# A change to a kernel

A Trainium2 kernel in raw Bass. Each change is traced through the code before it is run; then its result is given, and at the end why.

## The inputs

From the reference program:

~~~python
D_MODEL = 1024
BATCH = 1
SEQ = 256
DEPTH = 2
HEAD_DIM = 64
MIX_WIDTH = D_MODEL
N_HEADS_A = (MIX_WIDTH // 2) // (2 * HEAD_DIM)
DV_A = 2 * HEAD_DIM
N_HEADS_B = (MIX_WIDTH // 2) // HEAD_DIM
DILATED_PATTERNS = ((128, 1), (512, 4), (2048, 16))
N_HEADS_C = (MIX_WIDTH // 2) // HEAD_DIM
MOBA_BLOCK = 256
MOBA_TOPK = 3
MOBA_Q_CHUNK = 16
N_HEADS_D = (MIX_WIDTH // 2) // HEAD_DIM
FORGET_BIAS_INIT = 4.0
Q_BLOCK = 128
NUM_BUCKETS = 32
MAX_DISTANCE = 128
N_BIAS_HEADS = max(N_HEADS_A + N_HEADS_B, N_HEADS_C)
D_FF = -(-8 * D_MODEL // (3 * 256)) * 256
LN_EPS = 1e-5
DEEPNORM_ALPHA = (2 * DEPTH) ** 0.25
DEEPNORM_BETA = (8 * DEPTH) ** -0.25
ATTN_SCALE = HEAD_DIM ** -0.5
AB_SIZES = [N_HEADS_A * 2 * HEAD_DIM, N_HEADS_A * 2 * HEAD_DIM, N_HEADS_A * DV_A,
            N_HEADS_B * HEAD_DIM, N_HEADS_B * HEAD_DIM, N_HEADS_B * HEAD_DIM]
CD_SIZES = [N_HEADS_C * HEAD_DIM] * 3 + [N_HEADS_D * HEAD_DIM] * 3 + [N_HEADS_D]
IN_AB = sum(AB_SIZES)
def setup_inputs(seed=0):
    out = dict(first_inputs(seed))
    for name, value in second_inputs(seed + 1).items():
        if name != "x":
            out[name + "_2"] = value
    return out
def setup_inputs(seed=0):
    import zlib
    import numpy as np
    out = dict(_drawn_inputs(seed))
    spreads = {}
    factors = {'b_ada': 2.987,
     'diff_subln_g': 8.0,
     'forget_b': 24.696,
     'ssd_conv_b_2': 3.359,
     's5_a_re_2': 64.0,
     's5_b_re_2': 2.892,
     's5_b_im_2': 2.887,
     's5_c_re_2': 2.883,
     's5_c_im_2': 2.886,
     's5_b_glu_2': 8.0,
     'attn_q_norm_2': 8.0,
     'attn_k_norm_2': 8.0,
     'attn_rel_bias_2': 8.0,
     'pool_scale_2': 3.12}
    for name, (base, spread) in spreads.items():
        noise = np.random.default_rng([zlib.crc32(name.encode()), seed]).standard_normal(out[name].shape)
        drawn = base * np.exp(spread * noise) if base else spread * noise
        out[name] = jnp.asarray(drawn.astype(out[name].dtype))
    for name, factor in factors.items():
        out[name] = (out[name] * factor).astype(out[name].dtype)
    return out
~~~

## The kernel

This version passes the check below. Parts that the changes do not touch are left out, as marked.

~~~python
from contextlib import ExitStack
import numpy as np
import concourse.bass as bass
from concourse import mybir
F32 = mybir.dt.float32
F32R = mybir.dt.float32r
BF16 = mybir.dt.bfloat16
ACT = mybir.ActivationFunctionType
ALU = mybir.AluOpType
AX = mybir.AxisListType
P = 128
T = 256
TT = T // P
D = 1024
KC = D // P
# ... lines 16 to 30 left out
START, _n = {}, 0
for _name, _count in _PHASES:
    START[_name] = _n
    _n += _count
UNITS = _n
# ... lines 36 to 41 stand in the diff
    0, 16, 32, 48, 56, 88, 92, 96, 100, 104, 105, 106)
NCOL = 107
# ... lines 44 to 58 left out
    add = np.stack([causal] * 4 + [dilated] * 8 + [causal] * 8).astype(np.float32)
# ... lines 60 to 65 left out
def build_program(nc, a, out):
    ctx = ExitStack()
    with ctx:
        def sb(name, shape, dt=F32):
            return ctx.enter_context(nc.sbuf_tensor("s_" + name, shape, dt))
        def sem(name):
            return ctx.enter_context(nc.semaphore(name))
        bank = [ctx.enter_context(nc.psum_tensor(f"bank{i}", [P, 512], F32)) for i in range(8)]
# ... lines 74 to 78 left out
        hH = sb("hH", [P, KC, T], F32R)
        hL = sb("hL", [P, KC, T], F32R)
        mix = sb("mix", [P, 10368])
# ... lines 82 to 84 left out
        ident = sb("ident", [P, P])
        ones = sb("ones", [P, P])
        zeros = sb("zeros", [P, 640], BF16)
        cols = sb("cols", [P, NCOL])
        colC = sb("colC", [P, 48])
        adaC = sb("adaC", [P, 2, 32])
        flip = sb("flip", [P, P])
        lower = sb("lower", [P, P])
        upper = sb("upper", [P, P])
        silc = sb("silc", [P, KC])
        wsmall = sb("wsmall", [P, 2, KC, 8])
# ... lines 96 to 101 stand in the diff
            v = region[:, at:at + size]
# ... lines 103 to 116 left out
        lnv = carve(mix, 1024, 2, D)
# ... lines 118 to 121 left out
        raw_full = [sem(f"raw_full{i}") for i in range(RING)]
        ada_full = [sem(f"ada_full{i}") for i in range(2)]
        hi_ready, lo_ready, unit_used = sem("hi_ready"), sem("lo_ready"), sem("unit_used")
        proj_evac = sem("proj_evac")
        ada_step = [sem(f"ada_step{i}") for i in range(2)]
        ada_mm = [sem(f"ada_mm{i}") for i in range(2)]
# ... lines 128 to 134 stand in the diff
            sem(s) for s in ("s_ready", "s_max", "p_ready", "pT_ready", "pT_copied", "o_ready", "o_done"))
        var_ready, std_ready, ln_loaded, ln_used = (sem(s) for s in ("var_ready", "std_ready", "ln_loaded", "ln_used"))
        v_step, a_step, g_step, p_step = sem("v_step"), sem("a_step"), sem("g_step"), sem("p_step")
        setup_in, toep_out, toep_in, out_done = (sem(s) for s in ("setup_in", "toep_out", "toep_in", "out_done"))
        events = {}
        def ev(name):
            if name not in events:
                events[name] = sem("e_" + name)
            return events[name]
# ... lines 144 to 177 left out
        ones_col = ones[:, 0:1]
# ... lines 179 to 182 left out
        mv = carve(small, 56, 2, 2)
        std = carve(small, 60, 2)
        rstd = carve(small, 62, 2)
# ... lines 186 to 188 left out
        eps_ln = small[:, 136:137]
# ... lines 190 to 196 left out
        SET = 6144
# ... lines 198 to 200 left out
        addc = mix[0:20, SET + 640:SET + 1024]
        table = mix[0:NUM_BUCKETS, SET + 1024:SET + 1044]
        relrow = mix[0:8, SET + 1044:SET + 1301]
# ... lines 204 to 210 stand in the diff
        uT = carve(mix, 5144, 4, T)
        xsn = carve(mix, 6168, TT, 512)
        xdt = carve(mix, 7192, TT, 512)
# ... lines 214 to 236 left out
        def head_bcast(h):
            return ident[0:8, h:h + 1].to_broadcast([8, P])
        TRD, n_groups = {}, 0
# ... lines 240 to 249 stand in the diff
            pe.wait_ge(ev("dt_cum"), 1)
            for tt in range(TT):
                for i, src in enumerate((cumT, dtT)):
                    at = 16 * tt + 8 * i
# ... lines 254 to 260 left out
            for g in range(2):
                B, C = xbcT[:, 4 + g, :], xbcT[:, 6 + g, :]
                mm(bank[3 + g][:, 0:T], B[:, 0:P], C, start=True, stop=True)
                mm(bank[3 + g][:, T:T + P], B[:, P:T], C[:, P:T], start=True, stop=True).then_inc(ev("g_mm"), 1)
# ... lines 265 to 300 left out
            for o in range(4):
                if o >= 2:
                    pe.wait_ge(ev("sig_done"), o - 1)
# ... lines 304 to 310 stand in the diff
                A(xs, xs, ACT.Silu).then_inc(ev("xbc_silu"), 1)
            A(zn, zn, ACT.Silu).then_inc(ev("z_silu"), 1)
            act_e.wait_ge(ev("dtc_ready"), 1)
            act_e.wait_ge(ev("xs_tr"), 1)
            A(xsn[:, 0, :], bank[0][:], ACT.Copy)
            A(xsn[:, 1, :], bank[1][:], ACT.Copy).then_inc(ev("xsn_ready"), 1)
            act_e.wait_ge(ev("g_mm"), 2)
            A(G[:, 0, :], bank[3][:, 0:384], ACT.Copy)
            A(G[:, 1, :], bank[4][:, 0:384], ACT.Copy).then_inc(ev("g_ready"), 1)
            for h in range(8):
                act_e.wait_ge(ev("arg_done"), h + 1)
# ... lines 322 to 329 stand in the diff
            for o in range(4):
                act_e.wait_ge(ev("glu_mm"), o + 1)
                A(sig[:, o, :], bank[o % 2][:, 0:T], ACT.Sigmoid, bias=cols[:, C_GLUB + o:C_GLUB + o + 1])\
                    .then_inc(ev("sig_done"), 1)
            upper_part("o_even", 2)
            upper_part("o_even", 3)
        def even_dve(dve, step, split_py, transposed, lower_part):
            TTn, TS, STT = dve.tensor_tensor, dve.tensor_scalar, dve.scalar_tensor_tensor
# ... lines 338 to 340 left out
            STT(sp8[0], sp8[1], -1.0, sp8[1], ALU.mult, ALU.min).then_inc(ev("dt_abs"), 1)
# ... lines 342 to 398 left out
            for tt in range(TT):
                y = nat[:, tt, 0:512].rearrange("p (g d) -> p g d", g=2)
# ... lines 401 to 407 stand in the diff
                    .then_inc(ev("s5_y"), 1)
# ... lines 409 to 437 left out
        def odd_pe(pe, mm, transposed, attention):
            pe.wait_ge(proj_evac, PROJ["odd"] + 8 + EVAC0)
            for i, src in enumerate((qn, kn)):
                pe.wait_ge(ev("qk_norm"), i + 1)
                for c in range(4):
                    b = bank[2 * i + c // 2]
                    for tt in range(TT):
                        at = (c % 2) * T + tt * P
# ... lines 446 to 450 left out
            transposed("o_odd", nat, 4)
            pe.wait_ge(ev("pool_in"), 16)
            pe.wait_ge(ev("pooled"), 4)
# ... lines 454 to 460 stand in the diff
            for b in range(2):
                last = A(qT[:, 2 * b:2 * b + 2, :], bank[b][:].rearrange("p (c t) -> p c t", c=2), ACT.Copy,
# ... lines 463 to 470 stand in the diff
                         scale=cols[:, C_PSCALE + g:C_PSCALE + g + 1])
                if g % 2:
                    last.then_inc(t32_ready, 1)
            upper_part("o_odd", 2)
            upper_part("o_odd", 3)
        def odd_dve(dve, step, split_py, transposed, lower_part, attention):
            TTn, TS = dve.tensor_tensor, dve.tensor_scalar
# ... lines 478 to 496 left out
            dve.wait_ge(ev("band_mask"), 1)
# ... lines 498 to 504 stand in the diff
        pooled = [pool_s[0][:, 0, :], pool_s[1][:, 1, :], pool_s[2][:, 2, :], pool_s[0][:, 3, :]]
        def pooling(pool, step):
            pool.wait_ge(proj_evac, PROJ["odd"] + 8 + EVAC0)
            src, at = uTo, 0
# ... lines 509 to 513 left out
            for g, (w, z) in enumerate(zip(POOL_WINDOWS, pooled)):
                step(pool.tensor_scalar(z[:, 16:T], z[:, 16:T], 1.0 / w, None, ALU.mult))
                step(pool.tensor_tensor(z[:, 0:16], z[:, 0:16], poolc[:, 16 * g:16 * g + 16], ALU.mult))
                pool.tensor_tensor(z, z, uTo[:, g, :], ALU.subtract).then_inc(ev("pooled"), 1)
# ... lines 518 to 569 left out
        def _(pool):
            step = Chain(pool, g_step)
            def load(dst, src, s=setup_in):
                pool.dma_start(dst, src).then_inc(s, 16)
# ... lines 574 to 679 left out
        def _(act_e):
            step = Chain(act_e, a_step)
            A = act_e.activation
            def split(slot, n, turn):
# ... lines 684 to 686 left out
                act_e.wait_ge(unit_used, n + (USED0 - RING + 1))
                A(wH[:, slot, :], raw[:, slot, :], ACT.Copy).then_inc(hi_ready, 1)
            def split_py(n):
                split(n % RING, n, n // RING + 1)
            def ada_evac(slot, cnt, gdst=None, cdst=None, b=None):
                act_e.wait_ge(ada_mm[slot], cnt + 2)
                if gdst is not None:
                    A(gdst, bank[7][:], ACT.Copy, bias=1.0).then_inc(ada_out[slot], 1)
# ... lines 695 to 705 stand in the diff
                    with act_e.Fori(0, 2) as j:
                        it = m * 2 + j
                        for u in range(3):
                            n = n0 + u
                            act_e.wait_ge(unit_used, it * 3 + (n + USED0 + 1))
                            src = bank[4 + u][:].rearrange("p (a t) -> p a t", a=2)
                            if u == 0:
                                A(qT[:, bass.ds(it * 2, 2), :], src, ACT.Copy, scale=ATTN_SCALE).then_inc(proj_evac, 1)
                            elif u == 1:
                                A(kT[:, bass.ds(it * 2, 2), :], src, ACT.Copy).then_inc(proj_evac, 1)
                            else:
                                A(v[:, :, bass.ds(it * UC, UC)], src, ACT.Copy).then_inc(proj_evac, 1)
# ... lines 718 to 729 left out
            def attention(name):
# ... lines 731 to 747 left out
            def ffn(name, with_ada=False):
# ... lines 749 to 758 left out
                act_e.wait_ge(unit_used, n0 + USED0 + 2)
                hidden(0)
                split_py(n0 + 4)
                def body(i):
                    n = i * 3 + (n0 - 1)
                    s, turn = n0 + 2, i + ((n0 + 2) // RING + 1)
                    act_e.wait_ge(unit_used, n + (USED0 + 1))
# ... lines 766 to 770 left out
                if with_ada:
                    with act_e.Fori(0, 2) as m:
                        with act_e.Fori(0, 4) as j:
                            b = m * 4 + j
                            body(b + 1)
                            ada_evac(1, b + 6, cdst=adaC[:, 1, bass.ds(b * 4, 4)], b=7)
# ... lines 777 to 783 stand in the diff
                    src = mv[:, tt, 1:2] if scale is None else xss[:, tt:tt + 1]
                    A(std[:, tt:tt + 1], src, ACT.Sqrt, bias=eps, scale=scale or 1.0).then_inc(std_ready, 1)
            def load(dst, src):
                act_e.dma_start(dst, src).then_inc(ev("rows_in"), 16)
            act_e.dma_start(ident[:], a["k_ident"]).then_inc(ev("first_in"), 16)
# ... lines 789 to 795 left out
            for at, src in ((C_QN, a["attn_q_norm_2"]), (C_KN, a["attn_k_norm_2"])):
                load(rows[at:at + 1, 0:HD], src)
# ... lines 798 to 803 stand in the diff
            for b in range(4):
                ada_evac(b % 2, b // 2, cdst=adaC[:, 0, 4 * b:4 * b + 4])
# ... lines 806 to 812 left out
            A(small[0:8, 175:176], a8[:, 2:3], ACT.Exp).then_inc(ev("s5_dt"), 1)
            act_e.wait_ge(ev("s5_angle"), 1)
            step(A(s5c[:, 4, :], s5c[:, 7, :], ACT.Exp))
            A(s5c[:, 9, :], s5c[:, 8, :], ACT.Sin, scale=0.5).then_inc(ev("s5_sin"), 1)
            A(s5c[:, 1, :], s5c[:, 8, :], ACT.Sin).then_inc(ev("s5_sin"), 1)
            flipped("ab")
            e = 0
# ... lines 820 to 825 stand in the diff
                qkv(p, l)
                attention(p)
# ... lines 828 to 848 stand in the diff
                    act_e.wait_ge(ev("s5_tr"), 1)
                    A(RB[:, 0], bank[4][:].rearrange("p (m n) -> p m n", m=4), ACT.Copy)
# ... lines 851 to 857 stand in the diff
                    A(sp8[0], sp8[0], ACT.Ln, bias=1.0).then_inc(ev("dt_ln"), 1)
                for u in range(8):
                    n, k = START[p] + u, PROJ[p] + u
                    act_e.wait_ge(unit_used, n + USED0 + 1)
                    src = bank[4 + k % 3][:].rearrange("p (a t) -> p a t", a=2)
                    if l == 0:
                        dst = (zn[:, :, 256 * u:256 * u + 256] if u < 2 else
                               xpad[:, 2 * u - 4:2 * u - 2, 3:259] if u < 6 else uT[:, 2 * u - 12:2 * u - 10, :])
                    else:
                        dst = (qn, kn, v)[u // 2][:, :, 256 * (u % 2):256 * (u % 2) + 256] if u < 6 else \
                            uTo[:, 2 * u - 12:2 * u - 10, :]
# ... lines 869 to 881 stand in the diff
        def _(dve):
            step = Chain(dve, v_step)
            TTn, TS, STT = dve.tensor_tensor, dve.tensor_scalar, dve.scalar_tensor_tensor
            def split(slot, n):
# ... lines 886 to 888 left out
                TTn(wL[:, slot, :], raw[:, slot, :], wH[:, slot, :].bitcast(F32), ALU.subtract).then_inc(lo_ready, 1)
            def split_py(n):
                split(n % RING, n)
# ... lines 892 to 901 left out
            def lower_part(r, g):
# ... lines 903 to 910 stand in the diff
                    dve.wait_ge(tr_done, base + g + 1)
                    for c in (2 * g, 2 * g + 1):
                        src, dst = bank[4 + g][:, (c % 2) * T:(c % 2) * T + T], t32[:, c, :]
                        sc = scale(c) if scale else None
                        if offset:
                            last = TS(dst, src, sc, offset(c), ALU.mult, ALU.add)
                        elif sc is not None:
                            last = TS(dst, src, sc, None, ALU.mult)
                        else:
                            last = dve.tensor_copy(dst, src)
                    last.then_inc(t32_ready, 1)
                    if g:
                        lower_part(r, g - 1)
                lower_part(r, groups - 1)
# ... lines 925 to 935 left out
            def attention(name):
                g0, heads = HEAD0[name], HEADS[name]
                nfox = [0]
                def maxima(i):
# ... lines 940 to 955 left out
                    for tt, (lo, hi, bb) in enumerate(((0, 128, b0), (128, 384, b1))):
                        last = dve.tensor_tensor_reduce(out=sP[:, g % 3, lo:hi], in0=bank[g % 3][:, lo:hi], in1=bb,
                                                        scale=-1.0, scalar=3.0e38, op0=ALU.add, op1=ALU.min,
                                                        accum_out=mx[:, g % 3, tt:tt + 1])
                    last.then_inc(s_max, 1)
                def normalise(i):
# ... lines 962 to 968 left out
                    for tt in range(TT):
                        src, dst = bank[5 + g % 2][:, tt * dv:tt * dv + dv], nat[:, tt, oc:oc + dv]
# ... lines 971 to 983 left out
            def ffn(name, with_ada=False):
# ... lines 985 to 992 left out
                dve.wait_ge(unit_used, n0 + USED0 + 2)
                hidden(0, n0 + 4, (n0 + 4) % RING)
                def body(i):
# ... lines 996 to 999 left out
                    dve.wait_ge(unit_used, n + (USED0 + 3))
# ... lines 1001 to 1007 left out
# ... lines 1008 to 1019 stand in the diff
                    step(last)
                    step(STT(x[:, tt, :], x[:, tt, :], ALPHA, nat[:, tt, :], ALU.mult, ALU.add))
                    for h in range(2):
                        last = dve.bn_stats(stat[:, tt, 6 * h:6 * h + 6], x[:, tt, 512 * h:512 * h + 512])
                    step(last)
                    dve.bn_aggr(mv[:, tt, :], stat[:, tt, 0:12].rearrange("p (h s) -> p h s", h=2)).then_inc(var_ready, 1)
# ... lines 1026 to 1042 stand in the diff
                        if last:
                            ins.then_inc(ev("x_final"), 1)
                            continue
                        step(ins)
                    dve.tensor_tensor_reduce(out=nat[:, tt, :], in0=x[:, tt, :], in1=x[:, tt, :], scale=1.0, scalar=0.0,
                                             op0=ALU.mult, op1=ALU.add, accum_out=xss[:, tt:tt + 1]).then_inc(var_ready, 1)
                if last:
                    return
# ... lines 1051 to 1057 stand in the diff
            dve.memset(ones[:], 1.0)
            dve.memset(eps_ln, LN_EPS)
# ... lines 1060 to 1071 left out
            dve.wait_ge(setup_in, 16 * SETUP_LOADS)
            dve.wait_ge(ev("rows_in"), 16 * ROW_LOADS)
# ... lines 1074 to 1085 left out
            step(TTn(lam[0:1, 4:5], lam[0:1, 3:4], lam[0:1, 2:3], ALU.subtract))
            TS(lam[0:1, 5:6], lam[0:1, 4:5], -LAMBDA_INIT, None, ALU.add).then_inc(ev("lam_row"), 1)
# ... lines 1088 to 1093 stand in the diff
            TS(cols[:, C_QN:C_QN + 1], cols[:, C_QN:C_QN + 1], ATTN_SCALE, None, ALU.mult).then_inc(ev("cols_ready"), 1)
            ar, ai = colC[:, 0:16], colC[:, 16:32]
            co, si, fr, fi, mag, t5, dt, th, r, sh, t10, t11 = (s5c[:, n, :] for n in range(12))
# ... lines 1097 to 1119 left out
            step(TTn(th, t11, ar, ALU.mult))
# ... lines 1121 to 1131 stand in the diff
                    STT(F8[0], F8[1], -1.0, F8[1], ALU.mult, ALU.min).then_inc(ev("fd_abs"), 1)
                    dve.wait_ge(ev("fd_ln"), 1)
                    step(STT(F8[2], F8[1], 0.0, F8[0], ALU.max, ALU.add))
                    dve.tensor_tensor_scan(F8[3], ones[0:8, 0:1].to_broadcast([8, T]), F8[2], 0.0, ALU.mult, ALU.subtract)\
                        .then_inc(ev("fd_cum"), 1)
# ... lines 1137 to 1143 stand in the diff
                    dve.wait_ge(ev("fd_cols"), 1)
                    dve.tensor_copy(ccol[:, :, 0:8], bank[7][:, 0:16].rearrange("p (a h) -> p a h", a=TT))\
# ... lines 1146 to 1148 left out
                if l == 0:
# ... lines 1150 to 1156 left out
                    for tt in range(TT):
# ... lines 1158 to 1204 stand in the diff
            def unit_in(slot, n):
                pe.wait_ge(lo_ready, n + (LO0 + 1))
                return (wH[:, slot, :].rearrange("p (k c) -> p k c", k=KC), wL[:, slot, :].rearrange("p (k c) -> p k c", k=KC))
            def cols_unit(slot, n, dst):
# ... lines 1209 to 1215 left out
                last.then_inc(unit_used, 1)
            def toks_unit(slot, n, dst):
# ... lines 1218 to 1224 left out
                last.then_inc(unit_used, 1)
            def rows_unit(slot, n, H, L, k0, start, stop):
                pe.wait_ge(lo_ready, n + (LO0 + 1))
                wh, wl = (w[:, slot, :].rearrange("p (k c) -> p k c", k=2) for w in (wH, wL))
                for tt in range(TT):
                    for h in range(2):
                        for k in range(2):
                            c = slice(512 * h, 512 * h + 512)
                            ah, al = (z[:, k0 + k, tt * P:tt * P + P] for z in (H, L))
# ... lines 1234 to 1239 stand in the diff
                pe.wait_ge(ada_out[slot], cnt + 1)
                acc = ada_acc[:, slot, :]
                if gate:
                    mm(bank[7][:], ones[:], acc, start=True, stop=True).then_inc(ada_mm[slot], 1)
                else:
                    b = bank[7 if slot == 0 else 3]
# ... lines 1246 to 1260 stand in the diff
                for k in range(KC):
                    last = mm(bank[7][0:8, 0:T], wsmall[:, which, k, :], t32[:, k, :], start=(k == 0), stop=(k == KC - 1))
# ... lines 1263 to 1281 left out
            def attention(name):
# ... lines 1283 to 1358 left out
            pe.transpose(bank[0][:, 0:8], rows_c, ident[0:8, 0:8]).then_inc(ev("c_cols"), 1)
# ... lines 1360 to 1365 left out
            pe.wait_ge(setup_in, 16 * SETUP_LOADS)
            pe.wait_ge(ev("rows_in"), 16 * ROW_LOADS)
# ... lines 1368 to 1373 stand in the diff
            flipped("ab", 16)
# ... lines 1375 to 1381 stand in the diff
                pe.wait_ge(proj_evac, PROJ[p] + 12 + EVAC0)
# ... lines 1383 to 1395 left out
                ffn(f, with_ada=(l == 0))
# ... lines 1397 to 1403 stand in the diff
                    for i, src in enumerate((BP[:, 0].rearrange("p (m j) c -> p m (j c)", m=4),
                                             BP[:, 1].rearrange("p (m j) c -> p m (j c)", m=4), Cpad[:, 0], Cpad[:, 1])):
                        for m in range(4):
# ... lines 1407 to 1415 stand in the diff
                    n, k = START[p] + u, PROJ[p] + u
                    pe.wait_ge(proj_evac, k + EVAC0 - 2)
# ... lines 1418 to 1424 stand in the diff
def kernel(**inputs):
# ... lines 1426 to 1437 left out
~~~

## The check

Each version is built for the chip and then run in the instruction-level simulator with its race detector on. The run must end, and the outputs must be finite and agree with the reference within bounds. A version can fail by a data race, a semaphore race, a deadlock, NaN or inf, wrong values, a read of memory that it has not written, or a refusal by the build. The simulator fills memory that was never written with NaN and refuses most reads of bytes that still belong to an earlier tile.

## Change 1, to the kernel above

~~~diff
--- before.py
+++ after.py
@@ -36,6 +36,7 @@
 PROJ = {"ab": 0, "cd": 12, "even": 24, "odd": 32}
 TR = {n: i for i, n in enumerate(["ab", "o_ab", "ff0", "cd", "o_cd", "ff1", "f1a", "even", "o_even", "f2a", "f1b",
                                   "odd", "o_odd", "f2b"])}
+SUMS = {n: i for i, n in enumerate(["o_ab", "ff0", "o_cd", "ff1", "f1a", "o_even", "f2a", "f1b", "o_odd", "f2b"])}
 FFN = {n: i for i, n in enumerate(["ff0", "ff1", "f1a", "f2a", "f1b", "f2b"])}
 LO0 = USED0 = EVAC0 = 3
 C_FF1, C_MIX, C_FF2, C_CONVB, C_CONVW, C_SSDN, C_GLUB, C_PSCALE, C_S5D, C_SUBLN, C_QN, C_KN = (
@@ -96,6 +97,9 @@
         small = sb("small", [P, 512])
         s5c = sb("s5c", [P, 12, 16])
         poolc = sb("poolc", [P, 64])
+        diag = sb("diag", [P, TT, P])
+        lnC = sb("lnC", [P, 64])
+        lnS = sb("lnS", [P, 3, 16])
         nat = t32[:].rearrange("p k t -> p (k t)").rearrange("p (a n) -> p a n", a=TT)
         def carve(region, at, *shape):
             size = int(np.prod(shape))
@@ -128,7 +132,7 @@
         ada_out = [sem(f"ada_out{i}") for i in range(2)]
         nat_ready, tr_done, t32_ready, th_ready, tl_ready = (
             sem(s) for s in ("nat_ready", "tr_done", "t32_ready", "th_ready", "tl_ready"))
-        y_ready = sem("y_ready")
+        y_first = sem("y_first")
         sil_done, act_mul, act_hi, act_lo = (sem(s) for s in ("sil_done", "act_mul", "act_hi", "act_lo"))
         flip_mm, flip_out = sem("flip_mm"), sem("flip_out")
         s_ready, s_max, p_ready, pT_ready, pT_copied, o_ready, o_done = (
@@ -204,7 +208,7 @@
         toepA = mix[0:20, SET + 1304:SET + 1688]
         toepE = mix[0:8, SET + 1688:SET + 2072]
         dt2 = mix[32:48, SET + 2072:SET + 2074]
-        SETUP_LOADS, ROW_LOADS = 16, 17
+        SETUP_LOADS, ROW_LOADS = 16, 19
         zn = carve(mix, 0, TT, 512)
         xpad = carve(mix, 1024, 8, 259)
         xbcT = carve(mix, 3096, 8, T)
@@ -240,10 +244,12 @@
         for name in TR:
             TRD[name] = n_groups
             n_groups += 2 if name in ("o_even", "o_odd") else 4
-        LN_TR = {0: TR["ff0"], 1: TR["cd"], 2: TR["ff1"]}
+        T32 = {"ab": 0, "ff0": 4, "cd": 8, "ff1": 12, "even": 16, "o_even": 18, "o_odd": 20}
+        LN_TR = {0: "ff0", 1: "cd", 2: "ff1"}
         F8 = [late[0:8, 5632 + T * i:5632 + T * i + T] for i in range(4)]
         sq8 = carve(late, 5632, TT, 512)
         rows_c = mix[0:8, SET + 2080:SET + 2208]
+        rowL = mix[0:64, SET + 2208:SET + 2336]
         def even_pe(pe, mm, transposed, attention):
             u0 = PROJ["even"]
             pe.wait_ge(proj_evac, u0 + 8 + EVAC0)
@@ -304,7 +310,7 @@
                 for k in range(4):
                     last = mm(bank[o % 2][:, 0:T], wglu[:, k, o * P:o * P + P], gl[:, k, :], start=(k == 0), stop=(k == 3))
                 last.then_inc(ev("glu_mm"), 1)
-        def even_act(act_e, A, upper_part):
+        def even_act(act_e, A, transposed, upper_part):
             for k in range(4):
                 act_e.wait_ge(ev("conv_done"), k + 1)
                 xs = xbcT[:, 2 * k:2 * k + 2, :]
@@ -322,8 +328,7 @@
                 A(W[:, h % 2, :], W[:, h % 2, :], ACT.Exp).then_inc(ev("dec_done"), 1)
             act_e.wait_ge(ev("ssd_var"), 1)
             A(hstd[:, 0, 0:4], hstat[:, 0, 0:4], ACT.Sqrt, bias=eps_rms, scale=1.0 / 256).then_inc(ev("ssd_std"), 1)
-            upper_part("o_even", 0)
-            upper_part("o_even", 1)
+            transposed("o_even", lambda c: cols[:, C_SSDN + c:C_SSDN + c + 1], groups=2, direct=True)
             for m in range(4):
                 act_e.wait_ge(ev("s5_y"), m + 1)
                 A(gl[:, m, :], yT[:, m, :], ACT.Gelu_apprx_tanh).then_inc(ev("gelu_done"), 1)
@@ -401,7 +406,7 @@
                 TTn(y, y, hstd[:, 1, 2 * tt:2 * tt + 2].unsqueeze(2).to_broadcast([P, 2, 256]), ALU.mult).then_inc(nat_ready, 1)
             dve.wait_ge(nat_ready, 2 * TR["o_even"] + 2)
             dve.sem_inc(ev("ssd_done"), 1)
-            transposed("o_even", lambda c: cols[:, C_SSDN + c:C_SSDN + c + 1], groups=2)
+            transposed("o_even", lambda c: cols[:, C_SSDN + c:C_SSDN + c + 1], groups=2, direct=True)
             def s5_out(m):
                 dve.wait_ge(ev("s5_used"), 4 * m + 4)
                 STT(yT[:, m, :], uT[:, m, :], cols[:, C_S5D + m:C_S5D + m + 1], bank[2 + m % 2][:, 0:T], ALU.mult, ALU.add)\
@@ -454,7 +459,7 @@
             for g in range(4):
                 last = mm(bank[6 + g // 2][:, (g % 2) * T:(g % 2) * T + T], wpool[:, g, :], pooled[g], start=True, stop=True)
             last.then_inc(ev("pool_mm"), 1)
-        def odd_act(act_e, A, upper_part, attention):
+        def odd_act(act_e, A, transposed, upper_part, attention):
             act_e.wait_ge(ev("qk_var"), 1)
             A(hstd[:], hstat[:], ACT.Sqrt, bias=eps_rms, scale=1.0 / HD).then_inc(ev("qk_std"), 1)
             act_e.wait_ge(ev("qk_tr"), 1)
@@ -463,8 +468,7 @@
                          scale=cols[:, C_QN:C_QN + 1])
             last.then_inc(ev("q_done"), 1)
             attention("odd")
-            upper_part("o_odd", 0)
-            upper_part("o_odd", 1)
+            transposed("o_odd", groups=2, direct=True)
             act_e.wait_ge(ev("pool_mm"), 1)
             for g in range(4):
                 last = A(t32[:, 4 + g, :], bank[6 + g // 2][:, (g % 2) * T:(g % 2) * T + T], ACT.Copy,
@@ -498,7 +502,7 @@
             attention("odd")
             dve.wait_ge(o_done, HEAD0["odd"] + len(HEADS["odd"]))
             dve.sem_inc(nat_ready, 2)
-            transposed("o_odd", groups=2)
+            transposed("o_odd", groups=2, direct=True)
             for g in (2, 3):
                 lower_part(TR["o_odd"], g)
         POOL_WINDOWS = (2, 4, 8, 16)
@@ -695,11 +699,20 @@
                 else:
                     A(cdst, bank[b or (7, 3)[slot]][:, 0:4], ACT.Copy).then_inc(ada_out[slot], 1)
             def upper_part(name, g):
-                act_e.wait_ge(t32_ready, 4 * TR[name] + g + 1)
+                act_e.wait_ge(t32_ready, T32[name] + g + 1)
                 A(hH[:, 2 * g:2 * g + 2, :], t32[:, 2 * g:2 * g + 2, :], ACT.Copy).then_inc(th_ready, 1)
-            def transposed(name):
-                for g in range(4):
-                    upper_part(name, g)
+            def transposed(name, scale=None, groups=4, direct=False):
+                for g in range(groups):
+                    if not direct:
+                        upper_part(name, g)
+                        continue
+                    act_e.wait_ge(tr_done, TRD[name] + g + 1)
+                    for c in (2 * g, 2 * g + 1):
+                        last = A(hH[:, c, :], bank[4 + g][:, (c % 2) * T:(c % 2) * T + T], ACT.Copy,
+                                 scale=scale(c) if scale else 1.0)
+                    last.then_inc(th_ready, 1)
+            def sqrt_table():
+                step(A(small[:, 139:140], eps_ln, ACT.Sqrt))
             def qkv(name, l):
                 n0, u0 = START[name], PROJ[name]
                 with act_e.Fori(0, 2) as m:
@@ -777,7 +790,7 @@
                 with act_e.Fori(9 if with_ada else 1, FC - 1) as i:
                     body(i)
                 body(FC - 1)
-                split_py(n0 + 35)
+                sqrt_table()
             def root(e, scale, eps):
                 for tt in range(TT):
                     act_e.wait_ge(var_ready, 2 * e + tt + 1)
@@ -798,6 +811,8 @@
                 load(rows[at:at + 1, HD:P], src)
             load(rowC[0:16, :], a["s5_a_re_2"][0].rearrange("(n g) p -> n (g p)", g=2))
             load(rowC[16:32, :], a["s5_a_im_2"][0].rearrange("(n g) p -> n (g p)", g=2))
+            load(rowL[0:32, :], a["ln_g"].rearrange("l n (k p) -> (l n k) p", p=P))
+            load(rowL[32:64, :], a["ln_b"].rearrange("l n (k p) -> (l n k) p", p=P))
             load(dt2, a["s5_log_dt_2"][0].rearrange("(n g) -> n g", g=2))
             act_e.wait_ge(ev("c_cols"), 1)
             A(silc[:], bank[0][:, 0:8], ACT.Silu).then_inc(ev("silc"), 1)
@@ -820,6 +835,7 @@
             for l, (p, o, f) in enumerate((("ab", "o_ab", "ff0"), ("cd", "o_cd", "ff1"))):
                 if l == 1:
                     transposed(p)
+                    split_py(START[p] + 2)
                     act_e.wait_ge(ev("fd_abs"), 1)
                     step(A(F8[0], F8[0], ACT.Exp))
                     A(F8[0], F8[0], ACT.Ln, bias=1.0).then_inc(ev("fd_ln"), 1)
@@ -828,21 +844,25 @@
                 if l == 0:
                     act_e.wait_ge(ev("sub_var"), 1)
                     A(hstd[:, 0, 0:8], hstat[:, 0, 0:8], ACT.Sqrt, bias=eps_ln, scale=1.0 / P).then_inc(ev("sub_std"), 1)
-                transposed(o)
-                for u in range(4):
+                transposed(o, (lambda c: cols[:, C_SUBLN:C_SUBLN + 1] if c < 4 else 1.0) if l == 0 else None, direct=True)
+                sqrt_table()
+                for u in range(3):
                     split_py(START[o] + u + RING)
                 if l == 0:
                     flipped("cd")
                 root(e, None, eps_ln)
                 transposed(f)
+                split_py(START[f] + 2)
                 ffn(f, with_ada=(l == 0))
                 root(e + 1, None, eps_ln)
                 e += 2
             for l, (f1, p, o, f2) in enumerate((("f1a", "even", "o_even", "f2a"), ("f1b", "odd", "o_odd", "f2b"))):
                 if l == 1:
                     flipped("odd")
+                gain = lambda at, l=l: (lambda c: cols[:, at + 8 * l + c:at + 8 * l + c + 1])
                 root(e, 1.0 / D, eps_rms)
-                transposed(f1)
+                transposed(f1, gain(C_FF1), direct=True)
+                split_py(START[f1] + 2)
                 ffn(f1)
                 root(e + 1, 1.0 / D, eps_rms)
                 if l == 0:
@@ -851,7 +871,8 @@
                     A(RB[:, 1], bank[5][:].rearrange("p (m n) -> p m n", m=4), ACT.Copy)
                     A(CT[:, 0], bank[6][:].rearrange("p (m n) -> p m n", m=4), ACT.Copy)
                     A(CT[:, 1], bank[7][:].rearrange("p (m n) -> p m n", m=4), ACT.Copy, scale=-1.0).then_inc(ev("s5_bc"), 1)
-                transposed(p)
+                transposed(p, gain(C_MIX), direct=(l == 1))
+                split_py(START[p] + 2)
                 if l == 0:
                     act_e.wait_ge(ev("dt_abs"), 1)
                     step(A(sp8[0], sp8[0], ACT.Exp))
@@ -869,13 +890,15 @@
                     A(dst, src, ACT.Copy).then_inc(proj_evac, 1)
                     split_py(n + RING)
                 if l == 0:
-                    even_act(act_e, A, upper_part)
+                    even_act(act_e, A, transposed, upper_part)
                 else:
-                    odd_act(act_e, A, upper_part, attention)
-                for u in range(4):
+                    odd_act(act_e, A, transposed, upper_part, attention)
+                sqrt_table()
+                for u in range(3):
                     split_py(START[o] + u + RING)
                 root(e + 2, 1.0 / D, eps_rms)
-                transposed(f2)
+                transposed(f2, gain(C_FF2), direct=True)
+                split_py(START[f2] + 2)
                 ffn(f2)
                 e += 3
         @block.vector
@@ -903,8 +926,19 @@
                 dve.wait_ge(th_ready, 4 * r + g + 1)
                 TTn(hL[:, 2 * g:2 * g + 2, :], t32[:, 2 * g:2 * g + 2, :], hH[:, 2 * g:2 * g + 2, :].bitcast(F32),
                     ALU.subtract).then_inc(tl_ready, 1)
-            def transposed(name, scale=None, offset=None, whole=True, groups=4):
+            def transposed(name, scale=None, offset=None, whole=True, groups=4, direct=False):
                 r, base = TR[name], TRD[name]
+                if direct:
+                    for g in range(groups):
+                        dve.wait_ge(th_ready, 4 * r + g + 1)
+                        for c in (2 * g, 2 * g + 1):
+                            src, upper_c = bank[4 + g][:, (c % 2) * T:(c % 2) * T + T], hH[:, c, :].bitcast(F32)
+                            if scale:
+                                last = STT(hL[:, c, :], src, scale(c), upper_c, ALU.mult, ALU.subtract)
+                            else:
+                                last = TTn(hL[:, c, :], src, upper_c, ALU.subtract)
+                        last.then_inc(tl_ready, 1)
+                    return
                 if whole:
                     dve.wait_ge(tr_done, base + groups)
                 for g in range(groups):
@@ -1008,12 +1042,14 @@
                 with dve.Fori(9 if with_ada else 1, FC - 1) as i:
                     body(i)
                 body(FC - 1)
-                split_py(n0 + 35)
-            def used_all(name, count):
-                dve.wait_ge(unit_used, START[name] + count + USED0)
-            def layer_norm(e, gate):
-                dve.wait_ge(ln_loaded, 32 * (e + 1))
+            def y_in(tt, name):
+                if tt == 0:
+                    dve.wait_ge(y_first, SUMS[name] + 1)
+                else:
+                    dve.wait_ge(unit_used, START[name] + (33 if name in FFN else 4) + USED0)
+            def layer_norm(e, gate, y):
                 for tt in range(TT):
+                    y_in(tt, y)
                     for h in range(2):
                         last = TTn(nat[:, tt, 512 * h:512 * h + 512], bank[2 * tt + h][:],
                                    gate1[:, gate, 512 * h:512 * h + 512], ALU.mult)
@@ -1026,17 +1062,27 @@
                 for tt in range(TT):
                     dve.wait_ge(std_ready, 2 * e + tt + 1)
                     step(dve.reciprocal(rstd[:, tt:tt + 1], std[:, tt:tt + 1]))
-                    step(TS(x[:, tt, :], x[:, tt, :], mv[:, tt, 0:1], rstd[:, tt:tt + 1], ALU.subtract, ALU.mult))
-                    step(TTn(x[:, tt, :], x[:, tt, :], lnv[:, 0, :], ALU.mult))
-                    TTn(x[:, tt, :], x[:, tt, :], lnv[:, 1, :], ALU.add).then_inc(nat_ready if e < 3 else ev("x_one"), 1)
-                if e < 3:
-                    dve.wait_ge(nat_ready, 2 * LN_TR[e] + 2)
+                    TS(x[:, tt, :], x[:, tt, :], mv[:, tt, 0:1], rstd[:, tt:tt + 1], ALU.subtract, ALU.mult)\
+                        .then_inc(nat_ready if e < 3 else ev("x_norm"), 1)
+                if e == 3:
+                    affine(e)
+            def affine(e):
+                dve.wait_ge(ln_loaded, 32 * (e + 1))
+                if e == 3:
+                    dve.wait_ge(ev("x_norm"), 2)
                 else:
-                    dve.wait_ge(ev("x_one"), 2)
+                    dve.wait_ge(tr_done, TRD[LN_TR[e]] + 4)
+                for tt in range(TT):
+                    TTn(x[:, tt, :], x[:, tt, :], lnv[:, 0, :], ALU.mult).then_inc(ev("x_gain"), 1)
+                for tt in range(TT):
+                    dve.wait_ge(ev("x_gain"), 2 * e + tt + 1)
+                    TTn(x[:, tt, :], x[:, tt, :], lnv[:, 1, :], ALU.add).then_inc(ev("x_done"), 1)
+                dve.wait_ge(ev("x_done"), 2 * e + 2)
                 dve.sem_inc(ln_used, 1)
-            def rms(e, add=None, last=False):
+            def rms(e, add=None, y=None, last=False):
                 for tt in range(TT):
                     if add is not None:
+                        y_in(tt, y)
                         for h in range(2):
                             xs = x[:, tt, 512 * h:512 * h + 512]
                             ins = STT(xs, bank[2 * tt + h][:], add, xs, ALU.mult, ALU.add)
@@ -1051,7 +1097,7 @@
                 for tt in range(TT):
                     dve.wait_ge(std_ready, 2 * e + tt + 1)
                     step(dve.reciprocal(rstd[:, tt:tt + 1], std[:, tt:tt + 1]))
-                    TS(nat[:, tt, :], x[:, tt, :], rstd[:, tt:tt + 1], None, ALU.mult).then_inc(nat_ready, 1)
+                    TS(diag[:, tt, :], ident[:], rstd[:, tt:tt + 1], None, ALU.mult).then_inc(nat_ready, 1)
             for s, k in ((lo_ready, LO0), (unit_used, USED0), (proj_evac, EVAC0), (nat_ready, 2), (ada_mm[0], 1),
                          (ada_mm[1], 1), (ada_out[0], 1), (ada_out[1], 1)):
                 dve.sem_inc(s, k)
@@ -1088,6 +1134,7 @@
             dve.wait_ge(ev("lam_col"), 1)
             dve.tensor_copy(neg_lam, bank[2][:, 256:257])
             dve.wait_ge(ev("cols_tr"), 1)
+            dve.tensor_copy(lnC[:], bank[2][:, 176:240])
             dve.tensor_copy(colC[:], bank[2][:, 128:176]).then_inc(ev("cols_ready"), 1)
             step(dve.tensor_copy(cols[:], bank[2][:, 0:NCOL]))
             TS(cols[:, C_SUBLN:C_SUBLN + 1], cols[:, C_SUBLN:C_SUBLN + 1], 1.0 - LAMBDA_INIT, None, ALU.mult)
@@ -1121,11 +1168,21 @@
             step(TTn(r, t10, ai, ALU.mult))
             step(TTn(th, th, r, ALU.subtract))
             step(TTn(fi, th, t5, ALU.mult))
+            def join(e, l, at):
+                sh, sc = adaC[:, l, at:at + 8], adaC[:, l, at + 8:at + 16]
+                step(TS(sc, sc, 1.0, None, ALU.add))
+                step(TTn(lnS[:, e, 0:8], lnC[:, 8 * e:8 * e + 8], sc, ALU.mult))
+                step(TTn(lnS[:, e, 8:16], lnC[:, 32 + 8 * e:40 + 8 * e], sc, ALU.mult))
+                step(TTn(lnS[:, e, 8:16], lnS[:, e, 8:16], sh, ALU.add))
+            def normed(e):
+                name = LN_TR[e]
+                transposed(name, lambda c: lnS[:, e, c:c + 1], lambda c: lnS[:, e, 8 + c:9 + c], whole=False)
+                split_py(START[name] + 2)
+                affine(e)
             e = 0
             for l, (p, o, f) in enumerate((("ab", "o_ab", "ff0"), ("cd", "o_cd", "ff1"))):
-                col = lambda at, l=l: (lambda c: adaC[:, l, at + c:at + c + 1])
                 if l == 1:
-                    transposed(p, col(8), col(0), whole=False)
+                    normed(1)
                 if l == 1:
                     dve.wait_ge(ev("fd_mm"), 1)
                     step(TS(F8[1], bank[7][0:8, 0:T], a8[:, 0:1], -1.0, ALU.add, ALU.mult))
@@ -1137,7 +1194,7 @@
                 qkv(p, l)
                 if l == 0:
                     dve.wait_ge(ada_out[1], 7)
-                    step(TS(adaC[:, 0, 24:32], adaC[:, 0, 24:32], 1.0, None, ALU.add))
+                    join(0, 0, 16)
                     dve.wait_ge(flip_out, FLIP0["ab"] + 6)
                 else:
                     dve.wait_ge(flip_out, FLIP0["cd"] + 4)
@@ -1158,47 +1215,43 @@
                         v4 = nat[:, tt, 0:512].rearrange("p (h d) -> p h d", d=P)
                         TTn(v4, v4, hstd[:, 1, 4 * tt:4 * tt + 4].unsqueeze(2).to_broadcast([P, 4, P]), ALU.mult)\
                             .then_inc(nat_ready, 1)
-                    transposed(o, lambda c: cols[:, C_SUBLN:C_SUBLN + 1] if c < 4 else ones_col)
+                    transposed(o, lambda c: cols[:, C_SUBLN:C_SUBLN + 1] if c < 4 else ones_col, direct=True)
                 else:
                     dve.wait_ge(o_done, HEAD0[p] + len(HEADS[p]))
                     dve.sem_inc(nat_ready, 2)
-                    transposed(o)
-                for u in range(4):
+                    transposed(o, direct=True)
+                for u in range(3):
                     split_py(START[o] + u + RING)
-                used_all(o, 4)
-                layer_norm(e, 0)
-                transposed(f, col(24), col(16), whole=False)
+                layer_norm(e, 0, o)
+                normed(e)
                 ffn(f, with_ada=(l == 0))
-                used_all(f, 33)
-                layer_norm(e + 1, 1)
-                e += 2
                 if l == 0:
                     dve.wait_ge(ada_out[1], 15)
-                    TS(adaC[:, 1, 8:16], adaC[:, 1, 8:16], 1.0, None, ALU.add)
-                    step(TS(adaC[:, 1, 24:32], adaC[:, 1, 24:32], 1.0, None, ALU.add))
-            add = None
+                    join(1, 1, 0)
+                    join(2, 1, 16)
+                layer_norm(e + 1, 1, f)
+                e += 2
             for l, (f1, p, o, f2) in enumerate((("f1a", "even", "o_even", "f2a"), ("f1b", "odd", "o_odd", "f2b"))):
                 gain = lambda at, l=l: (lambda c: cols[:, at + 8 * l + c:at + 8 * l + c + 1])
-                rms(e, add)
-                transposed(f1, gain(C_FF1))
+                rms(e, 0.5 if l else None, "f2a")
+                transposed(f1, gain(C_FF1), direct=True)
+                split_py(START[f1] + 2)
                 ffn(f1)
-                used_all(f1, 33)
-                rms(e + 1, 0.5)
-                transposed(p, gain(C_MIX))
+                rms(e + 1, 0.5, f1)
+                transposed(p, gain(C_MIX), direct=(l == 1), whole=False)
+                split_py(START[p] + 2)
                 if l == 0:
                     even_dve(dve, step, split_py, transposed, lower_part)
                 else:
                     odd_dve(dve, step, split_py, transposed, lower_part, attention)
-                for u in range(4):
+                for u in range(3):
                     split_py(START[o] + u + RING)
-                used_all(o, 4)
-                rms(e + 2, 1.0)
-                transposed(f2, gain(C_FF2))
+                rms(e + 2, 1.0, o)
+                transposed(f2, gain(C_FF2), direct=True)
+                split_py(START[f2] + 2)
                 ffn(f2)
-                used_all(f2, 33)
-                add = 0.5
                 e += 3
-            rms(e, 0.5, last=True)
+            rms(e, 0.5, "f2b", last=True)
         @block.tensor
         def _(pe):
             mm = pe.matmul
@@ -1234,6 +1287,8 @@
                             for i, (s, w) in enumerate(((ah, wh), (ah, wl), (al, wh))):
                                 last = mm(bank[2 * tt + h][:], s, w[:, k, c], start=(start and k == 0 and i == 0),
                                           stop=(stop and k == 1 and i == 2), skip_group_check=True)
+                    if stop and tt == 0:
+                        last.then_inc(y_first, 1)
                 last.then_inc(unit_used, 1)
             def ada(l, slot, cnt, gate):
                 pe.wait_ge(ada_step[slot], cnt * 8 + 8)
@@ -1246,15 +1301,18 @@
                     for u in range(4):
                         last = mm(b[:, u:u + 1], acc[:, u * P:u * P + P], ones_col, start=True, stop=True)
                     last.then_inc(ada_mm[slot], 1)
-            def transposed(name, src, chunks=KC):
-                pe.wait_ge(nat_ready, 2 * TR[name] + 2)
-                for g in range(chunks // 2):
-                    for c in range(2):
-                        for tt in range(TT):
-                            k = 2 * g + c
-                            last = pe.transpose(bank[4 + g][:, c * T + tt * P:c * T + tt * P + P],
-                                                src[:, tt, k * P:k * P + P], ident[:])
-                    last.then_inc(tr_done, 1)
+            def transposed(name, src, chunks=KC, scaled=False):
+                for tt in range(TT):
+                    pe.wait_ge(nat_ready, 2 * TR[name] + tt + 1)
+                    for k in range(chunks):
+                        at = (k % 2) * T + tt * P
+                        dst, piece = bank[4 + k // 2][:, at:at + P], src[:, tt, k * P:k * P + P]
+                        if scaled:
+                            last = mm(dst, piece, diag[:, tt, :], start=True, stop=True)
+                        else:
+                            last = pe.transpose(dst, piece, ident[:])
+                        if tt and k % 2:
+                            last.then_inc(tr_done, 1)
             def split_ready(name):
                 pe.wait_ge(tl_ready, 4 * TR[name] + 4)
             def narrow(which):
@@ -1368,6 +1426,7 @@
             mm(bank[1][0:20, 0:TOEP], table, onehot, start=True, stop=True).then_inc(ev("toep_mm"), 1)
             pe.wait_ge(ev("dt_rows"), 1)
             pe.transpose(bank[2][:, 0:NCOL], rows, ident[0:NCOL, 0:NCOL])
+            pe.transpose(bank[2][:, 176:240], rowL, ident[0:64, 0:64])
             pe.transpose(bank[2][:, 128:176], rowC, ident[0:48, 0:48]).then_inc(ev("cols_tr"), 1)
             pe.wait_ge(ev("lam_row"), 1)
             mm(bank[2][:, 256:257], ones[0:1, :], lam[0:1, 5:6], start=True, stop=True).then_inc(ev("lam_col"), 1)
@@ -1375,7 +1434,7 @@
             for l, (p, o, f) in enumerate((("ab", "o_ab", "ff0"), ("cd", "o_cd", "ff1"))):
                 if l == 1:
                     transposed(p, x)
-                    pe.wait_ge(t32_ready, 4 * TR["cd"] + 4)
+                    pe.wait_ge(t32_ready, T32["cd"] + 4)
                     narrow(0).then_inc(ev("fd_mm"), 1)
                 split_ready(p)
                 qkv(p, l)
@@ -1397,7 +1456,7 @@
             for l, (f1, p, o, f2) in enumerate((("f1a", "even", "o_even", "f2a"), ("f1b", "odd", "o_odd", "f2b"))):
                 if l == 1:
                     flipped("odd", 48)
-                transposed(f1, nat)
+                transposed(f1, x, scaled=True)
                 ffn(f1)
                 if l == 0:
                     pe.wait_ge(ev("bp_ready"), 1)
@@ -1407,9 +1466,9 @@
                             last = pe.transpose(bank[4 + i][:, m * P:m * P + P], src[:, m, :], ident[:])
                     last.then_inc(ev("s5_tr"), 1)
                     pe.wait_ge(ev("s5_bc"), 1)
-                transposed(p, nat)
+                transposed(p, x, scaled=True)
                 if l == 0:
-                    pe.wait_ge(t32_ready, 4 * TR["even"] + 4)
+                    pe.wait_ge(t32_ready, T32["even"] + 4)
                     narrow(1).then_inc(ev("dt_mm"), 1)
                 split_ready(p)
                 for u in range(8):
@@ -1418,7 +1477,7 @@
                     (toks_unit if u < (2, 6)[l] else cols_unit)(n % RING, n, bank[4 + k % 3])
                 (even_pe if l == 0 else odd_pe)(pe, mm, transposed, attention)
                 out_proj(o)
-                transposed(f2, nat)
+                transposed(f2, x, scaled=True)
                 ffn(f2)
     return nc
 _SHAPE = (1, T, D)
~~~

### Trace

1. Hunks in order.
- New index tables `SUMS` and `T32`; `LN_TR` now holds names; `y_ready` is replaced by `y_first`.
- New SBUF: `diag` [128,2,128], `lnC` [128,64], `lnS` [128,3,16]. `rowL` is mix[0:64, 8352:8480]. ROW_LOADS goes 17 to 19.
- ACT: `transposed` gains a direct form writing `hH` from banks 4..7. `sqrt_table` writes small column 139. Some `split_py` calls move.
- DVE: `transposed` gains a direct form writing `hL`; `y_in` replaces `used_all`; `affine`, `join` and `normed` are new; `rms` writes `diag`.
- Setup: `lnC` is copied from bank 2 columns 176:240.
- PE: `y_first` increment, token-outer `transposed`, scaled form through `diag`, one more setup transpose.

2. Setup. Two loads on `rows_in` match 19; both PE and DVE wait 16*ROW_LOADS. `rowL` is [64,128], so the transpose fills [128,64] at bank 2 176:240, clear of 0:107, 128:176 and 256. DVE copies after `cols_tr`, attached to a later PE transpose; the Trainium skill's TensorE page says matmuls complete in program order. `rowL` starts at 6144+2208, right after `rows_c`, and ends at 8480 of 10368. Lines of the setup region are partly left out; the printed neighbours do not overlap.

3. `t32_ready`. Which phases still raise it? Non-direct: ab, ff0, cd, ff1, even, four each, giving 20. `upper_part("o_even",2)` waits 18+3=21, the next 22. For o_odd, ACT's own `if g % 2` increments give 23 and 24 and the waits are 20+3=23 and 24. The two o_even increments stand in left-out lines, consistent with four per phase earlier (two transposed plus two). PE waits `T32["cd"]+4`=12 and `T32["even"]+4`=20. The counts close.

4. PE `transposed`. For tt=0 it waits 2*TR+1, writes all chunks' first halves; for tt=1, odd k increments `tr_done`. With k=1,3,5,7 that is 4 (or 2 with 4 chunks), matching TRD. Might banks 4..7 still be read when tt=0 begins? In `layer_norm` the first `nat_ready` follows `std_ready`, hence ACT's `root`, hence flips and ffn evacuations before it. For ff0's ada columns in bank 7, DVE waits `ada_out[1]` 15 (1 initial plus counts 0..13) before `layer_norm(1)`. In even, the `hstd` values need the statistics of both tt, so evacuation of y precedes. Before the mix transpose of even, PE waits `s5_bc`. No overlap found.

5. Scaled form: `mm(dst, piece, diag)` gives piece.T @ diag, so column t is scaled by rstd[t], which is the normalised transpose. Each region is start and stop on its own; `first_mm` clears bits and not data, so earlier pieces in the bank survive. DVE's `diag` write increments `nat_ready`, and `x` was finished earlier on DVE. The next `diag` write comes after later PE products were waited for. Legal fp32 operands.

6. Direct form. ACT waits `tr_done` TRD+g+1, writes hH chunks 2g, 2g+1, then `th_ready`. DVE waits 4r+g+1, reads the same bank 4+g while ACT has moved to 4+g+1, so no same-bank access. `hL = src*scale - hH` uses one PSUM input. The PE matmuls that read the old hH and hL precede the transposes behind `tr_done`, and DVE's old reads of hH precede those matmuls through `tl_ready`. For o_even and o_odd, r's groups 2 and 3 come from `upper_part`, giving four `th_ready` and four `tl_ready`.

7. nat aliases t32: nat[:,1,0:512] is t32 chunks 4 and 5. ACT writes t32[:,4+g] in odd after its direct transpose. Its last wait is `tr_done` for g=1, which is raised at k=3 after tt=1's reads of chunks 0..3. PE has finished reading. In even, DVE's `th_ready` for g=1 implies the same.

8. Even with `whole=False`: DVE writes t32 group by group while PE transposes later groups. PE now reads `x`, not nat, so nothing is overwritten. The square scratch written to nat precedes `std_ready`, which DVE waited for.

9. `y_first`. The final rows unit has stop true; after tt=0, h=1 its last matmul increments once per phase in SUMS. DVE reads banks 0 and 1 while PE fills 2 and 3, distinct banks. For tt=1 DVE waits `unit_used` START+33+3 or START+4+3, the old totals. First phase o_ab waits 1, middle f1a waits 5, last f2b waits 10. Argument order `rms(e, 0.5 if l else None, "f2a")` fits add, y.

10. `affine`. For e=0..2 it waits TRD+4, so PE has read x before the gain. `x_gain` thresholds 2e+tt+1 and `x_done` 2e+2 follow four sequential calls. For e=3, `x_norm` 2. Could cd's ACT evacuation overwrite `lnv` while `affine(1)` reads it, since `tl_ready` is raised first? ACT waits `fd_abs`, which DVE raises only after `normed(1)` returns past the `x_done` wait. Closed. Could ffn buffers overlap lnv in the same way? The carves are left out; the printed lines show no such overlap.

11. Values. x̂*(g*(1+sc)) + b*(1+sc)+sh equals the former modulation. `join(0,0,16)` after `ada_out[1]` 7; rows (l n k) put e at 8e and 32+8e. `join(1,1,0)` and `join(2,1,16)` are stepped before use. The residual x receives g and b in `affine` before the next sum.

12. Splits. If ffn has 33 units, n0+35 is the next START+2; out_proj's u=3 with RING 3 is also START[f]+2. Both are restored after the transpose on ACT and DVE in the same order: cd, f, f1, p, f2. PE needs unit 2 only after `split_ready`. ACT's new `transposed` waits for f1, f2 and the odd mix depend on DVE's earlier `std_ready` chain, which ACT has already served through `root`; those for the o phases depend on `sub_std`, `ssd_std` or `o_done`, for which ACT's part also comes earlier in its program. No cycle appears.

13. `sqrt_table` reads `eps_ln`, written in setup; column 139 has left-out neighbours (136 is `eps_ln`, 175 is used), and no printed line claims it. Space grows by about 1.5 KiB per partition.

14. Weighing: the riskiest new access is `affine` reading lnv and rewriting x after the next phase has been released. The `tr_done` wait closes x and `fd_abs` closes the cd evacuation. No certain fault remains; unseen carves leave some doubt. The forecast is a pass.

Verdict before the run: it passes the check (chance of passing: 79 in 100).

### Result

The version passed the check.

## Why change 1 passed

A near version deadlocked:

~~~text
DeadlockException: Deadlock detected!
simulate(): machine quiescent with 53 timeline(s) still parked — deadlock:
  core 0 I-1183: parked on SemWait { wait: SyncWait { sync_type: semaphore, id: 117, ant_name: Some("t32_ready"), wait_mode: sem_ge_imm, wait_value: Some(9), wait_reg: None }, receive_overhead_ns: 8 }
  core 0 I-2744: parked on SemWait { wait: SyncWait { sync_type: semaphore, id: 118, ant_name: Some("th_ready"), wait_mode: sem_ge_imm, wait_value: Some(9), wait_reg: None }, receive_overhead_ns: 7 }
[cut]
~~~

From that version to this one:

~~~diff
--- before.py
+++ after.py
@@ -245,4 +245,5 @@
             TRD[name] = n_groups
             n_groups += 2 if name in ("o_even", "o_odd") else 4
+        T32 = {"ab": 0, "ff0": 4, "cd": 8, "ff1": 12, "even": 16, "o_even": 18, "o_odd": 20}
         LN_TR = {0: "ff0", 1: "cd", 2: "ff1"}
         F8 = [late[0:8, 5632 + T * i:5632 + T * i + T] for i in range(4)]
@@ -699,5 +700,5 @@
                     A(cdst, bank[b or (7, 3)[slot]][:, 0:4], ACT.Copy).then_inc(ada_out[slot], 1)
             def upper_part(name, g):
-                act_e.wait_ge(t32_ready, 4 * TR[name] + g + 1)
+                act_e.wait_ge(t32_ready, T32[name] + g + 1)
                 A(hH[:, 2 * g:2 * g + 2, :], t32[:, 2 * g:2 * g + 2, :], ACT.Copy).then_inc(th_ready, 1)
             def transposed(name, scale=None, groups=4, direct=False):
@@ -1434,5 +1435,5 @@
                 if l == 1:
                     transposed(p, x)
-                    pe.wait_ge(t32_ready, 4 * TR["cd"] + 4)
+                    pe.wait_ge(t32_ready, T32["cd"] + 4)
                     narrow(0).then_inc(ev("fd_mm"), 1)
                 split_ready(p)
@@ -1468,5 +1469,5 @@
                 transposed(p, x, scaled=True)
                 if l == 0:
-                    pe.wait_ge(t32_ready, 4 * TR["even"] + 4)
+                    pe.wait_ge(t32_ready, T32["even"] + 4)
                     narrow(1).then_inc(ev("dt_mm"), 1)
                 split_ready(p)
~~~

The easiest place to break is the numbering of `t32_ready`. Direct groups write `hH` from PSUM and leave that semaphore alone, while `th_ready` and `tl_ready` still rise four times per phase. The threshold `4 * TR[name] + g + 1` therefore overshoots after the first direct phase. The line `T32 = {"ab": 0, "ff0": 4, "cd": 8, ...}` counts only the phases that still increment, and `upper_part` waits `T32[name] + g + 1`.

The near version kept the old formula. For ff0, TR is 2, so group 0 waits 4*2+0+1 = 9. Four increments came from ab, none from o_ab. DVE raises two more for ff0, reaching 6, then `lower_part(r, 0)` waits `th_ready` at 4*2+0+1 = 9, which the parked `upper_part` would raise. Both printed waits have value 9. The message names no engine: I-1183 is likely the ACT wait and I-2744 the DVE one. With `T32` the ACT wait is 5, already met.

The PE waits had the same fault: 16 against a count of 12 at cd, and 32 against 20 at even (not run, as the near version stops at ff0). The rule comes from the code: for increments of 1 that land in order, a cumulative `wait_ge` threshold must be above the count before the increment it waits for and no higher than the count up to and including it.

The trace in hindsight. The forecast was right. Step 3 decided it: it totals 20 through even, then 21 to 24, matching every `T32` value. Step 7's "Its last wait is `tr_done` for g=1" holds for the direct transpose but not for ACT as a whole: before writing `t32[:, 4 + g, :]`, ACT also executes `act_e.wait_ge(ev("pool_mm"), 1)`. The order it concludes still holds. The other steps recount correctly. Step 3's two o_even increments, step 9's single unit with `stop`, step 10's carves and step 12's 33 units and "RING 3" rest on left-out lines. The pass settles these in the simulator, including the feared overlap of ffn buffers with `lnv`; it settles nothing about the chip.

To carry over. When some phases of a kernel stop incrementing a cumulative semaphore, recount every wait on it across all engines using only the phases that still increment; a shared phase index no longer gives the threshold.
